# A change to a kernel

A Trainium2 kernel in Tile. Each change is traced through the code before it is run; then its result is given, and at the end why.

## The inputs

From the reference program:

~~~python
D_MODEL = 1024
BATCH = 1
SEQ = 512
DEPTH = 1
A_HEADS = 16
A_HEAD_DIM = 64
A_WIDTH = A_HEADS * A_HEAD_DIM
DILATED_PATTERNS = ((128, 1), (512, 4), (2048, 16))
N_BUCKETS = 32
MAX_EXACT = N_BUCKETS // 2
MAX_DISTANCE = 2048
M_HEADS = 4
M_WIDTH = 2 * D_MODEL
M_HEAD_DIM = M_WIDTH // M_HEADS
CONV_K = 4
QKV_BLOCK = 4
CHUNK = 64
EPS = 1e-6
N_IN = 4 * A_WIDTH + 3 * M_WIDTH + 2 * D_MODEL
SPLIT_POINTS = (A_WIDTH, 2 * A_WIDTH, 3 * A_WIDTH, 4 * A_WIDTH, 4 * A_WIDTH + M_WIDTH, 4 * A_WIDTH + 2 * M_WIDTH, 4 * A_WIDTH + 3 * M_WIDTH)
kernel_name = 'hybrid_dilated_attn_mlstm_gated'
_first_inputs = setup_inputs
_narrow_inputs = setup_inputs
~~~

The reference program's inputs, by name, type and shape:

~~~text
x: float32 [1, 512, 1024]
norm_in_g: float32 [1, 1024]
w_in: float32 [1, 1024, 12288]
gate_b: float32 [1, 2048]
conv_w: float32 [1, 4, 2048]
conv_b: float32 [1, 2048]
wq_m: float32 [1, 512, 4, 4]
wk_m: float32 [1, 512, 4, 4]
wv_m: float32 [1, 512, 4, 4]
w_if: float32 [1, 6144, 8]
b_if: float32 [1, 8]
head_norm_g: float32 [1, 2048]
skip_m: float32 [1, 2048]
w_pa: float32 [1, 1024, 1024]
w_pb: float32 [1, 2048, 1024]
w_out: float32 [1, 1024, 1024]
rel_bias: float32 [32, 16]
norm_out_g: float32 [1024]
~~~

## The kernel

This version passes the check below. Lines that stand in the diff are not repeated here, as marked.

~~~python
# ... lines 1 to 3 stand in the diff
import concourse.bass as bass
import concourse.tile as tile
from concourse import mybir
from concourse._compat import with_exitstack
F32 = mybir.dt.float32
F32R = mybir.dt.float32r
I32 = mybir.dt.int32
AF = mybir.ActivationFunctionType
OP = mybir.AluOpType
P = 128
T = 512
NT = T // P
D = 1024
NK = D // P
MW = 2048
NMT = MW // P
HEADS_A = 16
HEADS_M = 4
EPS = 1e-6
NEG = -1.0e30
# ... lines 24 to 54 stand in the diff
        PE.matmul(ps, ll, rh, start=False, stop=last)
    def rsqrt(v, n, name):
        y = small(name + "_y", n)
        t = small(name + "_t", n)
        V.tensor_scalar(y.bitcast(I32), v.bitcast(I32), -0.5, float(0x5F3759DF), op0=OP.mult, op1=OP.add)
        for _ in range(3):
            V.tensor_tensor(t, y, y, op=OP.mult)
            V.tensor_tensor(t, t, v, op=OP.mult)
            V.tensor_scalar(t, t, -0.5, 1.5, op0=OP.mult, op1=OP.add)
            V.tensor_tensor(y, y, t, op=OP.mult)
# ... lines 65 to 77 stand in the diff
        order += [a["win"][CZM + 4 * h + c] for c in range(4)]
        order += [a["wpb"][h, c] for c in range(4)]
    for p in range(HEADS_A // 2):
        if p % 2 == 0:
            order += [a["win"][CV + p], a["win"][CV + p + 1]]
        order += [a["win"][c + p] for c in (CQ, CK, CZA)]
    for d in range(NK):
        order += [a["win"][CG + d], a["win"][CG + NK + d]]
    order += [a["wpa"][d] for d in range(NK)]
# ... lines 87 to 96 stand in the diff
    def weights(ahead=NAHEAD):
        while len(ready) < min(len(order), used[0] + 1 + ahead):
            load_weights()
        used[0] += 1
# ... lines 101 to 107 stand in the diff
        V.tensor_scalar(ms, ss, 1.0 / D, EPS, op0=OP.mult, op1=OP.add)
        r = rsqrt(ms, 1, "rx")
        V.tensor_scalar(xin[t], xin[t], r, None, op0=OP.mult)
        xs.append(xin[t])
    xh, xl = [], []
    for k in range(NK):
        ps = sc_bank("xT")
        for t in range(NT):
            PE.transpose(ps[:, t * P:(t + 1) * P], xs[t][:, k * P:(k + 1) * P], ident)
        h = slot("xh", F32R)[:, :T]
        l = slot("xl", F32R)[:, :T]
        g = pc[:, PC_NG + k:PC_NG + k + 1]
        A.activation(h, ps, AF.Copy, scale=g)
        V.scalar_tensor_tensor(l, ps, g, h.bitcast(F32), op0=OP.mult, op1=OP.subtract)
        xh.append(h)
        xl.append(l)
    def proj_t(name):
        hi, lo = weights()
        ps = mm_bank(name)
        for k in range(NK):
            c = slice(k * P, (k + 1) * P)
            mm3(ps, hi[:, c], lo[:, c], xh[k], xl[k], k == 0, k == NK - 1)
        return ps
    def proj_n(name):
        hl = [weights(), weights(NAHEAD - 1)]
        for t in range(NT):
            ps = mm_bank(name)[:, :256]
            tt = slice(t * P, (t + 1) * P)
            for k in range(NK):
                hi, lo = hl[k // 4]
# ... lines 138 to 151 stand in the diff
        V.tensor_scalar(c, xm[:, 0:T], w(0), half[:, 64 + ct:65 + ct], op0=OP.mult, op1=OP.add)
        for j in range(1, 4):
            V.scalar_tensor_tensor(c, xm[:, j:j + T], w(j), c, op0=OP.mult, op1=OP.add)
        th = slot("cth")[:, :T]
        A.activation(th, c, AF.Tanh)
        V.scalar_tensor_tensor(c, th, 1.0, c, op0=OP.add, op1=OP.mult)
        return c
    def split(src, name, n=T):
        h = slot(name + "h", F32R)[:, :n]
        l = slot(name + "l", F32R)[:, :n]
        A.activation(h, src, AF.Copy)
        V.tensor_sub(l, src, h.bitcast(F32))
        return h, l
    ust = [[slot("ust", F32R)[:, :512].rearrange("p (c m) -> p c m", c=4) for _ in range(4)] for _ in range(2)]
    def fold_gates():
        for m in range(2):
            for q in range(4):
# ... lines 169 to 178 stand in the diff
            u = slot("usum")[:, :128].rearrange("p (c g) -> p c g", c=NMT)
            first = True
            for n in ns:
                for o in range(4):
                    if first:
                        V.tensor_copy(u, wrep[n][:, :, o, :])
                        first = False
                    else:
                        V.tensor_add(u, u, wrep[n][:, :, o, :])
            for q in range(4):
                for g in range(2):
                    src = u[:, 4 * q:4 * q + 4, 4 * g:4 * g + 4]
                    uh = ust[m][q][:, :, 32 * g:32 * g + 4]
                    V.tensor_copy(uh, src)
                    V.tensor_sub(ust[m][q][:, :, 64 + 32 * g:68 + 32 * g], src, uh.bitcast(F32))
    def block_mats(names, h):
# ... lines 195 to 201 stand in the diff
        bq, bk = block_mats(("bqt", "bkt"), h)
        ps = sc_bank("M")
        for c in range(4):
            cc = slice(c * P, (c + 1) * P)
            PE.matmul(ps[:, cc], bk[:, cc], bq[:, cc], start=True, stop=True)
        Mh, Ml = slot("Mh", F32R)[:, :512], slot("Ml", F32R)[:, :512]
        sc = 512.0 ** -0.5
# ... lines 209 to 216 stand in the diff
    for ct in range(NMT):
        h, c = divmod(ct, 4)
        ps = proj_t("xm")
        if c == 0:
            Mh, Ml = fold_qk(h)
            sps = [sc_bank("S") for _ in range(3)]
# ... lines 223 to 234 stand in the diff
        kh, kl = split(ps, "kp")
        mh, ml = split(m[:, 3:], "xm")
        if ct == 0:
            fold_gates()
        for i, (w, x) in enumerate(((1, mh), (1, ml), (0, ch), (0, cl))):
            PE.matmul(gps, ust[w][ct // 4][:, ct % 4, :], x, start=ct == 0 and i == 0,
                      stop=ct == NMT - 1 and i == 3)
        for j in range(NT):
            t0 = j * P
            q0 = min(t0, T - 256)
            b, o = ((0, 0), (1, 0), (2, 0), (2, 256))[j]
            ss = slice(t0, t0 + P)
            mm3(sps[b][:, o:o + T - q0], kh[:, ss], kl[:, ss], ch[:, q0:], cl[:, q0:], c == 0 and j < 3, c == 3 and j != 2)
        if c == 3:
            sr = wide("sraw")
            A.activation(sr[:, 0:512], sps[0], AF.Copy)
            A.activation(sr[:, 512:896], sps[1][:, :384], AF.Copy)
            A.activation(sr[:, 896:1152], sps[2][:, :256], AF.Copy)
            A.activation(sr[:, 1152:1280], sps[2][:, 384:], AF.Copy)
            sraw.append(sr)
    def row(name, dt=F32):
        return slot(name, dt)[:4, :T]
    s1, s2, li, f = row("s1"), row("s2"), row("li"), row("f")
    V.tensor_copy(s2, gps[96:100])
    V.tensor_add(f, gps[32:36], s2)
    V.tensor_scalar(f, f, bif[:, 1:2], None, op0=OP.add)
    V.tensor_copy(s1, gps[64:68])
    V.tensor_add(li, gps[0:4], s1)
    V.tensor_scalar(li, li, bif[:, 0:1], None, op0=OP.add)
    nab, ex, u1, lnu, d1, t1 = (row(n) for n in ("nab", "ex", "u1", "lnu", "d1", "t1"))
    V.scalar_tensor_tensor(nab, f, -1.0, f, op0=OP.mult, op1=OP.min)
    A.activation(ex, nab, AF.Exp)
    V.tensor_scalar(u1, ex, 1.0, None, op0=OP.add)
    A.activation(lnu, u1, AF.Ln)
    V.scalar_tensor_tensor(d1, u1, -1.0, ex, op0=OP.add, op1=OP.subtract)
    V.tensor_scalar(t1, ex, 0.5, -1.0, op0=OP.mult, op1=OP.add)
    V.tensor_mul(d1, d1, t1)
    V.tensor_add(lnu, lnu, d1)
    lf = row("lf")
    V.scalar_tensor_tensor(lf, f, 0.0, lnu, op0=OP.min, op1=OP.subtract)
    ones = row("ones")
    G.memset(ones, 1.0)
    bb, aa, AA, em = row("bb"), row("aa"), row("AA"), row("em")
    V.tensor_tensor_scan(bb, ones, lf, 0.0, op0=OP.mult, op1=OP.add)
    V.tensor_sub(aa, li, bb)
    V.tensor_tensor_scan(AA, aa, aa, 0.0, op0=OP.max, op1=OP.max)
    V.tensor_add(em, bb, AA)
    A.activation(em, em, AF.Exp, scale=-1.0)
    ps = sc_bank("aT")
    for t in range(NT):
# ... lines 285 to 298 stand in the diff
        th = [slot("tho")[:, :T] for _ in range(NT)]
        for c in range(2):
            for t, ps in proj_n("om"):
                A.activation(th[t][:, 256 * c:256 * c + 256], ps, AF.Tanh, scale=0.5)
        return th
    def silu2(ps, name):
        z = slot(name)[:, :T]
        A.activation(z, ps, AF.Tanh, scale=0.5)
        V.scalar_tensor_tensor(z, z, 1.0, ps, op0=OP.add, op1=OP.mult)
        return z
    def head(h):
        bv, = block_mats(("bv",), h)
        ps = sc_bank("Abc")
        PE.matmul(ps, sel[:, h, :], Ah, start=True, stop=False)
        PE.matmul(ps, sel[:, h, :], Al, start=False, stop=True)
        Abc = slot("Abc")[:, :T]
        A.activation(Abc, ps, AF.Copy)
        wh, wl = wide_t("Wh"), wide_t("Wl")
        sr = sraw[h]
        off = (0, 512, 896, 1152)
        for j in range(NT):
            t0 = j * P
            n = T - t0
            aj = aT[:, j, 0, h:h + 1]
            e = slot("E")[:, :n]
            V.scalar_tensor_tensor(e[:, :P], Abc[:, t0:t0 + P], aj, cmask, op0=OP.subtract, op1=OP.max)
            A.activation(e[:, :P], e[:, :P], AF.Exp, scale=-1.0)
            if n > P:
                A.activation(e[:, P:], Abc[:, t0 + P:], AF.Exp, scale=-1.0, bias=aj)
            oo = slice(off[j], off[j] + n)
            V.tensor_mul(e, sr[:, oo], e)
            A.activation(wh[:, oo], e, AF.Copy)
            V.tensor_sub(wl[:, oo], e, wh[:, oo].bitcast(F32))
# ... lines 332 to 338 stand in the diff
            ps = sc_bank("v")
            for c in range(4):
                cc = slice(c * P, (c + 1) * P)
                PE.matmul(ps[:, cc], xm[c][:, s * P:(s + 1) * P], bv[:, cc], start=True, stop=True)
            v1, v2 = slot("vh", F32R)[:, :514], slot("vl", F32R)[:, :514]
            G.memset(v1[:, 512:].bitcast(F32), 1.0)
            G.memset(v2[:, 512:].bitcast(F32), 0.0)
            A.activation(v1[:, :512], ps, AF.Copy)
            V.tensor_sub(v2[:, :512], ps, v1[:, :512].bitcast(F32))
            vh.append(v1)
            vl.append(v2)
        tho = gate_o(h)
        mv = small("mv", 8)
        rr = small("rr", 4)
        us = []
        for t in range(NT):
            pa = pv_bank("num")
            pb = pv_bank("num")
            for j in range(t + 1):
                tt = slice(off[j] + (t - j) * P, off[j] + (t - j + 1) * P)
                mm3(pa[:, :256], wh[:, tt], wl[:, tt], vh[j][:, :256], vl[j][:, :256], j == 0, j == t)
            for j in range(t + 1):
                tt = slice(off[j] + (t - j) * P, off[j] + (t - j + 1) * P)
                mm3(pb[:, :258], wh[:, tt], wl[:, tt], vh[j][:, 256:], vl[j][:, 256:], j == 0, j == t)
            u = tho[t]
            V.scalar_tensor_tensor(u[:, :256], tho[t][:, :256], 1.0, pa[:, :256], op0=OP.add, op1=OP.mult)
            V.scalar_tensor_tensor(u[:, 256:], tho[t][:, 256:], 1.0, pb[:, :256], op0=OP.add, op1=OP.mult)
            V.tensor_scalar(rr[:, t:t + 1], pb[:, 256:257], 2.0, None, op0=OP.mult)
            bs = small("bs", 6)
            V.bn_stats(bs, u)
            V.bn_aggr(mv[:, 2 * t:2 * t + 2], bs)
            us.append(u)
        V.scalar_tensor_tensor(rr, rr, -1.0, rr, op0=OP.mult, op1=OP.max)
        V.scalar_tensor_tensor(rr, aT[:, :, 1, h], 2.0, rr, op0=OP.mult, op1=OP.max)
        V.reciprocal(rr, rr)
        va = small("va", 4)
        V.tensor_mul(va, mv.rearrange("p (t w) -> p t w", w=2)[:, :, 1], rr)
        V.tensor_mul(va, va, rr)
        V.tensor_scalar(va, va, EPS, None, op0=OP.add)
        rs = rsqrt(va, 4, "rh")
        V.tensor_mul(rs, rs, rr)
        for t in range(NT):
            V.tensor_scalar(us[t], us[t], mv[:, 2 * t:2 * t + 1], rs[:, t:t + 1], op0=OP.subtract, op1=OP.mult)
        z = [silu2(proj_t("zm"), "zm") for c in range(4)]
# ... lines 383 to 389 stand in the diff
            ct = 4 * h + c
            ps = sc_bank("hT")
            for t in range(NT):
                PE.transpose(ps[:, t * P:(t + 1) * P], us[t][:, c * P:(c + 1) * P], ident)
            V.scalar_tensor_tensor(sx[c], ps, hs[:, ct:ct + 1], sx[c], op0=OP.mult, op1=OP.add)
            V.tensor_mul(z[c], sx[c], z[c])
            h_, l_ = split(z[c], "y")
            yh.append(h_)
            yl.append(l_)
        for dp in range(4):
            hi, lo = weights()
            for dd in range(2):
                d = 2 * dp + dd
                ps = mm_bank("ym")
                for c in range(4):
                    cc = slice(c * 256 + dd * P, c * 256 + (dd + 1) * P)
                    mm3(ps, hi[:, cc], lo[:, cc], yh[c], yl[c], c == 0, c == 3)
                if h == 0:
                    ym[d] = slot("ymacc")[:, :T]
                    A.activation(ym[d], ps, AF.Copy)
# ... lines 410 to 430 stand in the diff
        if h == 0:
            fr = rel_rows()
    yaf = []
    vv = None
    for p in range(HEADS_A // 2):
        if p % 2 == 0:
            vv = []
            for t, ps in proj_n("va"):
                v = slot("va", F32R)[:, :512].rearrange("p (h w c) -> p h w c", h=4, w=2)
                src = ps.rearrange("p (h c) -> p h c", h=4)
                A.activation(v[:, :, 0, :], src, AF.Copy, scale=0.5)
                V.scalar_tensor_tensor(v[:, :, 1, :], src, 0.5, v[:, :, 0, :].bitcast(F32),
                                       op0=OP.mult, op1=OP.subtract)
                vv.append(v)
        qps = proj_t("qa")
        qh = [slot("qh", F32R)[:, :T] for _ in range(2)]
        ql = [slot("ql", F32R)[:, :T] for _ in range(2)]
        for w in range(2):
            src = qps[64 * w:64 * w + 64]
            for o in (0, 64):
                A.activation(qh[w][o:o + 64], src, AF.Copy, scale=0.125)
            for o in (0, 64):
                V.scalar_tensor_tensor(ql[w][o:o + 64], src, 0.125, qh[w][64 * w:64 * w + 64].bitcast(F32),
                                       op0=OP.mult, op1=OP.subtract)
        kps = proj_t("ka")
        kk = [slot("kk", F32R)[:, :T] for _ in range(2)]
        for w in range(2):
            src = kps[64 * w:64 * w + 64]
            o, o2 = 64 * w, 64 - 64 * w
            A.activation(kk[w][o:o + 64], src, AF.Copy)
            V.tensor_sub(kk[w][o2:o2 + 64], src, kk[w][o:o + 64].bitcast(F32))
        z = silu2(proj_t("za"), "za")
        ya = slot("ya")[:, :T]
        tmp = slot("yt")[:, :T]
# ... lines 465 to 472 stand in the diff
                n = P * (i + 1)
                N = max(n, 256)
                ps = sc_bank("sa")
                qq = slice(i * P, (i + 1) * P)
                PE.matmul(ps[:, :N], qh[w][:, qq], kk[w][:, :N], start=True, stop=False)
                PE.matmul(ps[:, :N], ql[w][:, qq], kk[w][:, :N], start=False, stop=True)
                s = pt[:, P * (i * (i + 1) // 2):][:, :n]
                mx, sm = small("mx", 1), small("sm", 1)
                V.tensor_tensor_reduce(s, ps[:, :n], tb[:, 512 - n:], op0=OP.add, op1=OP.min, scale=-1.0,
                                       scalar=3.0e38, accum_out=mx)
                A.activation(s, s, AF.Exp, scale=-1.0, bias=mx, accum_out=sm)
                V.reciprocal(sm, sm)
                V.tensor_scalar(s, s, sm, None, op0=OP.mult)
                pr.append(s)
            po = pv_bank("pv")
            pth, ptl = wide_t("pTh"), wide_t("pTl")
            off = (0, 512, 896, 1152)
            for j in range(NT):
                t0 = j * P
                q0 = min(t0, T - 256)
                ps = sc_bank("pT")
                for i in range(j, NT):
                    PE.transpose(ps[:, i * P:(i + 1) * P], pr[i][:, t0:t0 + P], ident)
                th, tl = pth[:, off[j]:off[j] + T - q0], ptl[:, off[j]:off[j] + T - q0]
                if q0 < t0:
                    G.memset(th[:, :t0 - q0].bitcast(F32), 0.0)
                    G.memset(tl[:, :t0 - q0].bitcast(F32), 0.0)
                A.activation(th[:, t0 - q0:], ps[:, t0:], AF.Copy)
                V.tensor_sub(tl[:, t0 - q0:], ps[:, t0:], th[:, t0 - q0:].bitcast(F32))
                lv = vv[j][:, 2 * (p % 2) + w].rearrange("p w c -> p (w c)")
                PE.matmul(po[:, q0:], lv, th, start=j == 0, stop=False)
                PE.matmul(po[:, q0:], lv, tl, start=False, stop=j == NT - 1)
            o, o2 = 64 * w, 64 - 64 * w
            A.activation(tmp[o:o + 64], po[o2:o2 + 64], AF.Copy)
            V.tensor_add(ya[o:o + 64], po[o:o + 64], tmp[o:o + 64])
        V.tensor_mul(ya, ya, z)
        yaf.append(ya)
    ga = []
    for d in range(NK):
        for g in range(2):
            ps = proj_t("gate")
            th = slot("thg")[:, :T]
            A.activation(th, ps, AF.Tanh, scale=0.5, bias=hs[:, 32 + 8 * g + d:33 + 8 * g + d])
            if g == 0:
# ... lines 517 to 524 stand in the diff
        hi, lo = weights()
        ps = mm_bank("ya")
        for c in range(NK):
            cc = slice(c * P, (c + 1) * P)
            mm3(ps, hi[:, cc], lo[:, cc], yah[c], yal[c], c == 0, c == NK - 1)
        V.scalar_tensor_tensor(ga[d], ga[d], 1.0, ps, op0=OP.add, op1=OP.mult)
        V.tensor_add(ga[d], ga[d], ym[d])
        h_, l_ = split(ga[d], "mg")
# ... lines 533 to 540 stand in the diff
            wl_ = wide_t("woh"), wide_t("wol")
        else:
            wl_ = None
        pieces = []
        for c in range(2):
            cc = slice(512 * c, 512 * c + 512)
            if wl_ is None:
                pieces.append(split(raw[:, cc], "wo"))
            else:
                A.activation(wl_[0][:, cc], raw[:, cc], AF.Copy)
                V.tensor_sub(wl_[1][:, cc], raw[:, cc], wl_[0][:, cc].bitcast(F32))
                pieces.append((wl_[0][:, cc], wl_[1][:, cc]))
        woh.append([x[0] for x in pieces])
# ... lines 554 to 561 stand in the diff
            ps = mm_bank("out")
            for d in range(NK):
                mm3(ps, mh[d][:, tt], ml[d][:, tt], woh[d][c], wol[d][c], d == 0, d == NK - 1)
            V.scalar_tensor_tensor(xr[:, cc], ps, 0.5, xr[:, cc], op0=OP.mult, op1=OP.add)
            junk = slot("junk")[:, :T]
            A.activation(junk, xr[:, cc], AF.Square, accum_out=sq[:, c:c + 1])
        ms = small("mso", 1)
        V.tensor_add(ms, sq[:, 0:1], sq[:, 1:2])
        V.tensor_scalar(ms, ms, 1.0 / D, EPS, op0=OP.mult, op1=OP.add)
        r = rsqrt(ms, 1, "ro")
# ... lines 572 to 579 stand in the diff
NWIDE = 4
NWT = 4
def _bucket(dist):
    with np.errstate(divide="ignore"):
        d = np.maximum(dist, 16).astype(np.float32) / np.float32(16)
        large = 16 + (np.log(d) / np.float32(math.log(2048 / 16)) * np.float32(16)).astype(np.int32)
    return np.where(dist < 16, dist, np.minimum(large, 31))
def _constants():
    j = np.arange(640)
    dist = 511 - j
    ok = (dist >= 0) & (j < 639)
    count = (ok & (dist <= 128)).astype(np.int64) + (ok & (dist % 4 == 0)) + (ok & (dist % 16 == 0))
    lnmask = np.where(count > 0, np.log(np.maximum(count, 1)), NEG).astype(np.float32)
    b = _bucket(np.clip(dist, 0, 511))
    onehot = (np.arange(32)[:, None] == b[None, :]).astype(np.float32)
    s, t = np.arange(P)[:, None], np.arange(P)[None, :]
    return {
        "onehot": onehot,
        "lnmask": np.ascontiguousarray(np.broadcast_to(lnmask, (16, 640))),
        "ident": np.eye(P, dtype=np.float32),
        "cmask": np.where(t < s, BIG, 0.0).astype(np.float32),
        "sel": np.ascontiguousarray(np.broadcast_to(np.eye(4, dtype=np.float32)[:, :, None], (4, 4, P))),
    }
def _layouts(i):
    def cols(v, n):
        return v.reshape(n, P).T
    w = i["w_in"][0]
    tform = w.reshape(NK, P, 96, P).transpose(2, 1, 0, 3).reshape(96, P, 1024)
    nform = w.reshape(2, 4, P, 48, 256).transpose(3, 0, 2, 1, 4).reshape(96, P, 1024)
    win = tform.copy()
    for c0, c1 in ((CV, CZA), (COM, CG)):
        win[c0:c1] = nform[c0:c1]
    pc = np.concatenate([
        cols(i["norm_in_g"][0], NK),
        i["conv_w"][0].reshape(4, NMT, P).transpose(2, 1, 0).reshape(P, 64),
        cols(i["conv_b"][0], NMT), cols(i["head_norm_g"][0], NMT), cols(i["skip_m"][0], NMT),
        cols(i["gate_b"][0], NMT)], axis=1)
    def blockdiag(m, transposed):
        o = np.zeros((NMT, 32, 4, 32, 4), m.dtype)
        m = m.reshape(NMT, 32, 4, 4)
        for g in range(32):
            o[:, g, :, g, :] = m[:, g].transpose(0, 2, 1) if transposed else m[:, g]
        return o.reshape(HEADS_M, 4, P, P).transpose(0, 2, 1, 3).reshape(HEADS_M, P, 512)
    mats = (i["wq_m"][0], i["wk_m"][0], i["wv_m"][0])
    brow = np.stack([m.reshape(NMT, P, 4).transpose(1, 0, 2) for m in mats], axis=1)
    wrep = np.repeat(i["w_if"][0].reshape(3, NMT, 32, 1, 32), 4, axis=3).reshape(3, NMT, P, 4, 8)
    wrep = wrep.transpose(0, 2, 1, 3, 4)
    return {
        "x": i["x"][0],
        "win": win,
        "wpb": i["w_pb"][0].reshape(4, 4, P, 4, 256).transpose(0, 3, 2, 1, 4).reshape(4, 4, P, 1024),
        "wpa": i["w_pa"][0].reshape(NK, P, NK, P).transpose(2, 1, 0, 3).reshape(NK, P, 1024),
        "w_out": i["w_out"][0],
        "pc": pc,
        "bqt": blockdiag(mats[0], True),
        "bkt": blockdiag(mats[1], True),
        "bv": blockdiag(mats[2], False),
        "brow": brow,
        "wrep": wrep,
        "bif": i["b_if"][0].reshape(2, 4).T,
        "rel_bias": i["rel_bias"],
        "norm_out_g": i["norm_out_g"],
    }
def kernel(**inputs):
    import concourse.bacc as _bacc
    from concourse.bass_utils import run_bass_kernel_spmd as _run
    host = {k: np.asarray(v) for k, v in inputs.items()}
    feeds = {**_layouts(host), **_constants()}
    nc = _bacc.Bacc("TRN2", target_bir_lowering=False, num_devices=1)
    arrays, aps = {}, {}
    for name, v in feeds.items():
        v = np.ascontiguousarray(v)
        arrays[f"in_{name}_dram"] = v
        aps[name] = nc.dram_tensor(f"in_{name}_dram", v.shape, mybir.dt.from_np(v.dtype), kind="ExternalInput").ap()
    out = nc.dram_tensor("out_0_dram", (T, D), F32, kind="ExternalOutput").ap()
    with tile.TileContext(nc) as tc:
        hybrid_layer(tc, aps, out)
    r = _run(nc, [arrays], core_ids=[0])
    return r.results[0]["out_0_dram"].reshape(1, T, D)
~~~

## The check

Each version is built for the chip and then run in the instruction-level simulator with its race detector on. The run must end, and the outputs must be finite and agree with the reference within bounds. A version can fail by a data race, a semaphore race, a deadlock, NaN or inf, wrong values, a read of memory that it has not written, or a refusal by the build. The simulator fills memory that was never written with NaN and refuses most reads of bytes that still belong to an earlier tile. Tile gives a tile its slot at its first write; tiles of one tag take their slots in the order in which the code first writes them, while other ready work may be reordered; a deadlock over slots is found when the kernel is built.

## Change 1, to the kernel above

~~~diff
--- before.py
+++ after.py
@@ -1,3 +1,4 @@
+import heapq
 import math
 from contextlib import ExitStack
 import numpy as np
@@ -24,31 +25,254 @@
 BIG = 1.0e30
 CQ, CK, CV, CZA, CXM, CZM, COM, CG = 0, 8, 16, 24, 32, 48, 64, 80
 PC_NG, PC_CW, PC_CB, PC_HG, PC_SK, PC_GB, PC_N = 0, 8, 72, 88, 104, 120, 136
+class Buf:
+    def __init__(self, make, tag, row, psum=False):
+        self.make, self.tag, self.row, self.psum = make, tag, row, psum
+        self.real, self.left, self.log = None, 0, []
+    def get(self):
+        if self.real is None:
+            self.real = self.make()
+        return self.real
+class View:
+    def __init__(self, buf, shadow, chain=()):
+        self.buf, self.shadow, self.chain = buf, shadow, chain
+    def then(self, f):
+        return View(self.buf, f(self.shadow), self.chain + (f,))
+    def get(self):
+        x = self.buf.get()
+        for f in self.chain:
+            x = f(x)
+        return x
+    def __getitem__(self, key):
+        return self.then(lambda x: x[key])
+    def rearrange(self, *a, **k):
+        return self.then(lambda x: x.rearrange(*a, **k))
+    def to_broadcast(self, s):
+        return self.then(lambda x: x.to_broadcast(s))
+    def bitcast(self, d):
+        return self.then(lambda x: x.bitcast(d))
+    @property
+    def cols(self):
+        return math.prod(self.shadow.shape[1:])
+    def box(self):
+        ap = self.shadow.ap
+        if self.buf.psum:
+            return 0, 1, 0, 1
+        if self.buf.row is None:
+            o = self.shadow.offset
+            return 0, 1, o, o + 1 + sum(s * (n - 1) for s, n in ap)
+        p, f = divmod(self.shadow.offset, self.buf.row)
+        return p, p + ap[0][1], f, f + 1 + sum(s * (n - 1) for s, n in ap[1:])
+class Op:
+    def __init__(self, eng, fn, args, kw, prio):
+        self.eng, self.fn, self.args, self.kw, self.prio = eng, fn, args, kw, prio
+        self.need, self.users, self.allocs = set(), [], []
+        self.ready = 0.0
+class Recorder:
+    ENGINES = ("tensor", "vector", "scalar", "gpsimd", "sync")
+    def __init__(self, nc, base):
+        self.nc, self.base, self.ops = nc, base, []
+        self.caps, self.order = {}, {}
+        self.ahead = 0
+    def engine(self, name):
+        rec = self
+        class Proxy:
+            def __getattr__(self, fn):
+                return lambda *a, **k: rec.add(name, fn, a, k)
+        return Proxy()
+    def buf(self, make, shape, dt, tag=None, cap=1, psum=False, dram=False):
+        steps, s = [], 1
+        for n in reversed(shape):
+            steps.insert(0, [s, n])
+            s *= n
+        shadow = bass.AP(tensor=self.base, offset=0, ap=steps)
+        if dt != F32:
+            shadow = shadow.bitcast(dt)
+        if tag is not None:
+            self.caps[tag] = cap
+        return View(Buf(make, tag, None if dram else s // shape[0], psum), shadow)
+    def add(self, eng, fn, args, kw):
+        op = Op(eng, fn, args, kw, len(self.ops) - self.ahead)
+        ins = [x for x in (*args[1:], *(v for k, v in kw.items() if k != "accum_out")) if isinstance(x, View)]
+        outs = [x for x in (args[0], kw.get("accum_out")) if isinstance(x, View)]
+        for v in ins:
+            self.depend(op, v, False)
+        for v in outs:
+            self.depend(op, v, True)
+        op.bufs = {v.buf for v in (*ins, *outs)}
+        for b in op.bufs:
+            b.left += 1
+        op.cost, op.after = self.cost(op, ins, outs)
+        self.ops.append(op)
+    def depend(self, op, v, write):
+        b, (p0, p1, f0, f1) = v.buf, v.box()
+        if not b.log and b.tag is not None:
+            assert write
+            op.allocs.append(b)
+            self.order.setdefault(b.tag, []).append(b)
+        keep = []
+        for e in b.log:
+            o, w, q0, q1, g0, g1 = e
+            if o is not op and (w or write) and p0 < q1 and q0 < p1 and f0 < g1 and g0 < f1:
+                op.need.add(o)
+                if write and p0 <= q0 and q1 <= p1 and f0 <= g0 and g1 <= f1:
+                    continue
+            keep.append(e)
+        keep.append((op, write, p0, p1, f0, f1))
+        b.log = keep
+    @staticmethod
+    def cost(op, ins, outs):
+        if not outs:
+            return 60, 100
+        out, n = outs[0], outs[0].cols
+        src = ins[0] if ins else out
+        if op.fn == "dma_start":
+            return 60, 0
+        if op.eng == "tensor":
+            if op.fn == "transpose":
+                return 4 * 64 / 2.4 if n > 8 else 27, 250
+            rate = 1 if src.shadow.dtype == F32R else 4
+            if rate == 1 and n < 256:
+                return 213, 250
+            return max(rate * n / 2.4, 213 if rate == 4 else 0), 250
+        if op.eng == "scalar":
+            extra = sum(93 for k in ("scale", "bias") if isinstance(op.kw.get(k), View))
+            extra += 93 if "accum_out" in op.kw else 0
+            return 0.833 * n + (50 if src.buf.psum else 93) + extra, 140
+        if op.eng == "gpsimd":
+            return 2.0 * n + 40 if op.fn != "memset" else 0.9 * n + 30, 140
+        fast = op.fn in ("tensor_scalar", "tensor_copy", "memset") and not src.buf.psum
+        per = 0.52 if fast else 1.04
+        if op.fn in ("bn_stats",):
+            n = src.cols
+        if op.fn == "reciprocal":
+            per = 6.25
+        if op.fn == "tensor_tensor_scan":
+            per = 2.08
+        return per * n + 68, 140
+    def issue(self, reserve):
+        todo = {}
+        for op in self.ops:
+            op.users, op.ready = [], 0.0
+            todo[op] = len(op.need)
+        for op in self.ops:
+            for o in op.need:
+                o.users.append(op)
+        free = dict(self.caps)
+        left = {b: b.left for op in self.ops for b in op.bufs}
+        pending = {t: list(bs) for t, bs in self.order.items()}
+        ready = {e: [] for e in self.ENGINES}
+        idle = {e: 0.0 for e in self.ENGINES}
+        link, hw = 0.0, 0.0
+        events, seq, done = [], 0, []
+        def at(t, kind, what):
+            nonlocal seq
+            seq += 1
+            heapq.heappush(events, (t, seq, kind, what))
+        def room(op):
+            for b in op.allocs:
+                earlier = pending[b.tag].index(b)
+                if free[b.tag] < 1 + min(earlier, reserve.get(b.tag, 1 << 30)):
+                    return False
+            return True
+        for op in self.ops:
+            if not todo[op]:
+                at(0.0, "ready", op)
+        while events:
+            now = events[0][0]
+            while events and events[0][0] <= now:
+                _, _, kind, what = heapq.heappop(events)
+                if kind == "ready":
+                    heapq.heappush(ready[what.eng], (what.prio, id(what), what))
+                elif kind == "free":
+                    free[what.tag] += 1
+            for e in self.ENGINES:
+                if idle[e] > now or not ready[e]:
+                    continue
+                blocked, op = [], None
+                while ready[e]:
+                    x = heapq.heappop(ready[e])
+                    if room(x[2]):
+                        op = x[2]
+                        break
+                    blocked.append(x)
+                    if len(blocked) > 40:
+                        break
+                for x in blocked:
+                    heapq.heappush(ready[e], x)
+                if op is None:
+                    continue
+                for b in op.allocs:
+                    free[b.tag] -= 1
+                    pending[b.tag].remove(b)
+                done.append(op)
+                op.start = now
+                end = now + op.cost
+                idle[e] = end
+                at(end, "idle", e)
+                seen = end + op.after
+                if e == "sync":
+                    shape = next(x.shadow.shape for x in op.args if isinstance(x, View))
+                    hw = max(hw, now) + 450
+                    begin = max(link, hw + 650)
+                    link = begin + max(math.prod(shape) * 4 / 359, 64)
+                    seen = link + 900
+                for u in op.users:
+                    lag = 0 if e == u.eng == "tensor" else op.after
+                    u.ready = max(u.ready, seen if e == "sync" else end + lag)
+                    todo[u] -= 1
+                    if not todo[u]:
+                        at(max(u.ready, now), "ready", u)
+                for b in op.bufs:
+                    left[b] -= 1
+                    if not left[b] and b.tag is not None:
+                        at(seen, "free", b)
+        if len(done) < len(self.ops):
+            return None
+        return max(idle.values()), done
+    def run(self, reserves):
+        best = None
+        for r in reserves:
+            got = self.issue(r)
+            if got is not None and (best is None or got[0] < best[0]):
+                best = got
+        for op in best[1]:
+            a = [x.get() if isinstance(x, View) else x for x in op.args]
+            k = {n: x.get() if isinstance(x, View) else x for n, x in op.kw.items()}
+            getattr(getattr(self.nc, op.eng), op.fn)(*a, **k)
+        return best[0]
 @with_exitstack
 def hybrid_layer(ctx, tc, a, out):
     nc = tc.nc
-    V, A, PE, G = nc.vector, nc.scalar, nc.tensor, nc.gpsimd
+    R = Recorder(nc, a["win"].tensor)
+    V, A, PE, G, SP = (R.engine(e) for e in ("vector", "scalar", "tensor", "gpsimd", "sync"))
     cpool = ctx.enter_context(tc.tile_pool(name="const", bufs=1))
     upool = ctx.enter_context(tc.tile_pool(name="slots", bufs=1))
     wpool = ctx.enter_context(tc.tile_pool(name="weights", bufs=1))
     spool = ctx.enter_context(tc.tile_pool(name="small", bufs=1))
     dpool = ctx.enter_context(tc.tile_pool(name="dram", bufs=1, space=bass.MemoryType.DRAM))
     psum = ctx.enter_context(tc.tile_pool(name="psum", bufs=1, space=bass.MemoryType.PSUM))
-    def slot(name, dt=F32, p=P, n=516):
-        return upool.tile([p, n], dt, name=name, tag="u", bufs=NSLOT)
-    def bank(tag, name, bufs):
-        return psum.tile([P, 512], F32, name=name, tag=tag, bufs=bufs)
+    def tile_of(pool, shape, dt, name, tag, cap, psum=False):
+        return R.buf(lambda: pool.tile(shape, dt, name=name, tag=tag, bufs=cap), shape, dt, tag, cap, psum)
+    def slot(name, dt=F32):
+        return tile_of(upool, [P, 516], dt, name, "u", NSLOT)
     def mm_bank(name):
-        return bank("mm", name, 2)
+        return tile_of(psum, [P, 512], F32, name, "mm", 2, True)
     def sc_bank(name):
-        return bank("x", name, 6)
+        return tile_of(psum, [P, 512], F32, name, "x", 6, True)
     pv_bank = sc_bank
-    def wide(name, dt=F32, n=1280):
-        return upool.tile([P, n], dt, name=name, tag="w1280", bufs=NWIDE)
-    def wide_t(name, n=1408):
-        return upool.tile([P, n], F32R, name=name, tag="w1408", bufs=NWT)
+    def wide(name, dt=F32):
+        return tile_of(upool, [P, 1280], dt, name, "w1280", NWIDE)
+    def wide_t(name):
+        return tile_of(upool, [P, 1408], F32R, name, "w1408", NWT)
     def small(name, n):
-        return spool.tile([P, n], F32, name=name, tag=name, bufs=3)
+        return tile_of(spool, [P, 8], F32, name, "small", NSMALL)[:, :n]
+    def const(name, shape, dt=F32):
+        return R.buf(lambda: cpool.tile(shape, dt, name=name), shape, dt)
+    def raw_chunk(name, p=P):
+        return tile_of(wpool, [P, 1024], F32, name, "raw", NRAW)[:p]
+    def dram(name, shape):
+        return R.buf(lambda: dpool.tile(shape, F32, name=name), shape, F32, dram=True)
     def mm3(ps, lh, ll, rh, rl, first, last):
         PE.matmul(ps, lh, rh, start=first, stop=False)
         PE.matmul(ps, lh, rl, start=False, stop=False)
@@ -65,13 +289,13 @@
         return y
     xin = []
     for t in range(NT):
-        xt = wpool.tile([P, D], F32, name="xin", tag="raw", bufs=NRAW)
-        nc.sync.dma_start(xt, a["x"][t * P:(t + 1) * P, :])
+        xt = raw_chunk("xin")
+        SP.dma_start(xt, a["x"][t * P:(t + 1) * P, :])
         xin.append(xt)
-    ident = cpool.tile([P, P], F32, name="ident")
-    nc.scalar.dma_start(ident, a["ident"])
-    pc = cpool.tile([P, PC_N], F32, name="pc")
-    nc.scalar.dma_start(pc, a["pc"])
+    ident = const("ident", [P, P], F32)
+    SP.dma_start(ident, a["ident"])
+    pc = const("pc", [P, PC_N], F32)
+    SP.dma_start(pc, a["pc"])
     order = [a["win"][CXM + c] for c in range(NMT)]
     for h in range(HEADS_M):
         order += [a["win"][COM + 4 * h + c] for c in range(4)]
@@ -87,10 +311,10 @@
     ready = []
     used = [0]
     def load_weights():
-        raw = wpool.tile([P, 1024], F32, name="raw", tag="raw", bufs=NRAW)
-        nc.sync.dma_start(raw, order[len(ready)])
-        hi = wpool.tile([P, 1024], F32R, name="whi", tag="whi", bufs=NHL)
-        lo = wpool.tile([P, 1024], F32R, name="wlo", tag="wlo", bufs=NHL)
+        raw = raw_chunk("raw")
+        SP.dma_start(raw, order[len(ready)])
+        hi = tile_of(wpool, [P, 1024], F32R, "whi", "whi", NHL)
+        lo = tile_of(wpool, [P, 1024], F32R, "wlo", "wlo", NHL)
         A.activation(hi, raw, AF.Copy)
         V.tensor_sub(lo, raw, hi.bitcast(F32))
         ready.append((hi, lo))
@@ -101,7 +325,7 @@
         return ready[used[0] - 1]
     xs = []
     for t in range(NT):
-        sq = wpool.tile([P, 1024], F32, name="sq", tag="whi", bufs=NHL)
+        sq = tile_of(wpool, [P, 1024], F32, "sq", "whi", NHL)
         ss = small("ss", 1)
         A.activation(sq, xin[t], AF.Square, accum_out=ss)
         ms = small("ms", 1)
@@ -138,14 +362,14 @@
                 c = slice((k % 4) * 256, (k % 4 + 1) * 256)
                 mm3(ps, xh[k][:, tt], xl[k][:, tt], hi[:, c], lo[:, c], k == 0, k == NK - 1)
             yield t, ps
-    half = cpool.tile([P, 96], F32, name="half")
+    half = const("half", [P, 96], F32)
     V.tensor_scalar(half[:, 0:80], pc[:, PC_CW:PC_CW + 80], 0.5, None, op0=OP.mult)
-    hs = cpool.tile([P, 48], F32, name="hs")
+    hs = const("hs", [P, 48], F32)
     V.tensor_scalar(hs, pc[:, PC_HG:PC_HG + 48], 0.5, None, op0=OP.mult)
-    cmask = cpool.tile([P, P], F32, name="cmask")
-    nc.scalar.dma_start(cmask, a["cmask"])
-    bif = cpool.tile([4, 2], F32, name="bif")
-    nc.scalar.dma_start(bif, a["bif"])
+    cmask = const("cmask", [P, P], F32)
+    SP.dma_start(cmask, a["cmask"])
+    bif = const("bif", [4, 2], F32)
+    SP.dma_start(bif, a["bif"])
     def conv_silu(xm, ct):
         c = slot("conv")[:, :T]
         w = lambda j: half[:, ct * 4 + j:ct * 4 + j + 1]
@@ -169,10 +393,10 @@
                 G.memset(ust[m][q].bitcast(F32), 0.0)
         wrep = []
         brow = slot("brow")[:, :192].rearrange("p (n c o) -> p n c o", n=3, o=4)
-        nc.scalar.dma_start(brow, a["brow"])
+        SP.dma_start(brow, a["brow"])
         for n in range(3):
             w = slot("wrep")[:, :512].rearrange("p (c o g) -> p c o g", c=NMT, o=4)
-            nc.scalar.dma_start(w, a["wrep"][n])
+            SP.dma_start(w, a["wrep"][n])
             V.tensor_mul(w, w, brow[:, n, :, :, None].to_broadcast([P, NMT, 4, 8]))
             wrep.append(w)
         for m, ns in ((0, (0, 1)), (1, (2,))):
@@ -195,7 +419,7 @@
         out_ = []
         for n in names:
             b = slot(n)[:, :512]
-            nc.sync.dma_start(b, a[n][h])
+            SP.dma_start(b, a[n][h])
             out_.append(b)
         return out_
     def fold_qk(h):
@@ -209,8 +433,8 @@
         A.activation(Mh, ps, AF.Copy, scale=sc)
         V.scalar_tensor_tensor(Ml, ps, sc, Mh.bitcast(F32), op0=OP.mult, op1=OP.subtract)
         return Mh, Ml
-    xmd = dpool.tile([NMT, P, T], F32, name="xmd")
-    sxd = dpool.tile([NMT, P, T], F32, name="sxd")
+    xmd = dram("xmd", [NMT, P, T])
+    sxd = dram("sxd", [NMT, P, T])
     gps = pv_bank("gates")
     sps = None
     sraw = []
@@ -223,12 +447,12 @@
         m = slot("xm")[:, :T + 3]
         G.memset(m[:, 0:3], 0.0)
         A.activation(m[:, 3:], ps, AF.Copy)
-        nc.scalar.dma_start(xmd[ct], m[:, 3:])
+        SP.dma_start(xmd[ct], m[:, 3:])
         xc = conv_silu(m, ct)
         ch, cl = split(xc, "xc")
         s = slot("sx")[:, :T]
         V.tensor_scalar(s, xc, hs[:, 16 + ct:17 + ct], None, op0=OP.mult)
-        nc.scalar.dma_start(sxd[ct], s)
+        SP.dma_start(sxd[ct], s)
         ps = sc_bank("kp")
         cc = slice(c * P, (c + 1) * P)
         mm3(ps, Mh[:, cc], Ml[:, cc], ch, cl, True, True)
@@ -285,14 +509,14 @@
         tt = slice(t * P, (t + 1) * P)
         PE.transpose(ps[:, 8 * t:8 * t + 4], aa[:, tt], ident[:4, :4])
         PE.transpose(ps[:, 8 * t + 4:8 * t + 8], em[:, tt], ident[:4, :4])
-    aT = cpool.tile([P, NT, 2, 4], F32, name="aT")
+    aT = const("aT", [P, NT, 2, 4], F32)
     V.tensor_copy(aT.rearrange("p t w h -> p (t w h)"), ps[:, :32])
     Ah, Al = row("Ah", F32R), row("Al", F32R)
     A.activation(Ah, AA, AF.Copy)
     V.tensor_sub(Al, AA, Ah.bitcast(F32))
-    selr = cpool.tile([4, 4, P], F32, name="selr")
-    nc.scalar.dma_start(selr, a["sel"])
-    sel = cpool.tile([4, 4, P], F32R, name="sel")
+    selr = const("selr", [4, 4, P], F32)
+    SP.dma_start(selr, a["sel"])
+    sel = const("sel", [4, 4, P], F32R)
     V.tensor_copy(sel, selr)
     ym = [None] * NK
     def gate_o(h):
@@ -332,7 +556,7 @@
         xm = []
         for c in range(4):
             x_ = slot("xmr")[:, :T]
-            nc.sync.dma_start(x_, xmd[4 * h + c])
+            SP.dma_start(x_, xmd[4 * h + c])
             xm.append(x_)
         vh, vl = [], []
         for s in range(NT):
@@ -383,7 +607,7 @@
         sx = []
         for c in range(4):
             x_ = slot("sxr")[:, :T]
-            nc.sync.dma_start(x_, sxd[4 * h + c])
+            SP.dma_start(x_, sxd[4 * h + c])
             sx.append(x_)
         yh, yl = [], []
         for c in range(4):
@@ -410,21 +634,21 @@
                 else:
                     V.tensor_add(ym[d], ym[d], ps)
     def rel_rows():
-        onehot = wpool.tile([32, 640], F32, name="onehot", tag="raw", bufs=NRAW)
-        nc.scalar.dma_start(onehot, a["onehot"])
-        relb = cpool.tile([32, HEADS_A], F32, name="relb")
-        nc.scalar.dma_start(relb, a["rel_bias"])
-        lnm = wpool.tile([16, 640], F32, name="lnm", tag="raw", bufs=NRAW)
-        nc.scalar.dma_start(lnm, a["lnmask"])
-        frow = wpool.tile([16, 640], F32, name="frow", tag="raw", bufs=NRAW)
+        onehot = raw_chunk("onehot", 32)[:, :640]
+        SP.dma_start(onehot, a["onehot"])
+        relb = const("relb", [32, HEADS_A], F32)
+        SP.dma_start(relb, a["rel_bias"])
+        lnm = raw_chunk("lnm", 16)[:, :640]
+        SP.dma_start(lnm, a["lnmask"])
+        frow = raw_chunk("frow", 16)[:, :640]
         for c0 in (0, 320):
             ps = sc_bank("frow")[:16, :320]
             PE.matmul(ps, relb, onehot[:, c0:c0 + 320], start=True, stop=True)
             V.tensor_add(frow[:, c0:c0 + 320], ps, lnm[:, c0:c0 + 320])
-        fd = dpool.tile([16, 640], F32, name="fd")
-        nc.scalar.dma_start(fd, frow)
-        fr = dpool.tile([16, P, 640], F32, name="fr")
-        nc.scalar.dma_start(fr, fd[:, None, :].to_broadcast([16, P, 640]))
+        fd = dram("fd", [16, 640])
+        SP.dma_start(fd, frow)
+        fr = dram("fr", [16, P, 640])
+        SP.dma_start(fr, fd[:, None, :].to_broadcast([16, P, 640]))
         return fr
     for h in range(HEADS_M):
         head(h)
@@ -465,8 +689,8 @@
         for w in range(2):
             hd = 2 * p + w
             tb = slot("tb")[:, :512]
-            nc.sync.dma_start(tb, bass.AP(tensor=fr.tensor, offset=fr.offset + hd * P * 640 + 127,
-                                          ap=[[639, P], [1, 512]]))
+            SP.dma_start(tb, fr[hd].then(lambda r: bass.AP(tensor=r.tensor, offset=r.offset + 127,
+                                                           ap=[[639, P], [1, 512]])))
             pt = wide("p")
             pr = []
             for i in range(NT):
@@ -517,8 +741,8 @@
                 ga.append(th)
             else:
                 V.scalar_tensor_tensor(ym[d], th, 1.0, ym[d], op0=OP.add, op1=OP.mult)
-    go = cpool.tile([P, D], F32, name="go")
-    nc.sync.dma_start(go, a["norm_out_g"][None, :].to_broadcast([P, D]))
+    go = const("go", [P, D], F32)
+    SP.dma_start(go, a["norm_out_g"][None, :].to_broadcast([P, D]))
     mh, ml, woh, wol = [], [], [], []
     yah, yal = zip(*[split(y, "ya") for y in yaf])
     for d in range(NK):
@@ -533,8 +757,8 @@
         mh.append(h_)
         ml.append(l_)
     for d in range(NK):
-        raw = wpool.tile([P, 1024], F32, name="raw", tag="raw", bufs=NRAW)
-        nc.sync.dma_start(raw, a["w_out"][d * P:(d + 1) * P, :])
+        raw = raw_chunk("raw")
+        SP.dma_start(raw, a["w_out"][d * P:(d + 1) * P, :])
         if d < 2:
             wl_ = wide("woh", F32R), wide("wol", F32R)
         elif d < 4:
@@ -554,8 +778,8 @@
         wol.append([x[1] for x in pieces])
     for t in range(NT):
         tt = slice(t * P, (t + 1) * P)
-        xr = wpool.tile([P, D], F32, name="xr", tag="raw", bufs=NRAW)
-        nc.sync.dma_start(xr, a["x"][tt, :])
+        xr = raw_chunk("xr")
+        SP.dma_start(xr, a["x"][tt, :])
         sq = small("sq2", 2)
         for c in range(2):
             cc = slice(512 * c, 512 * c + 512)
@@ -572,8 +796,11 @@
         for c in range(2):
             cc = slice(512 * c, 512 * c + 512)
             V.scalar_tensor_tensor(xr[:, cc], xr[:, cc], r, go[:, cc], op0=OP.mult, op1=OP.mult)
-            nc.sync.dma_start(out[tt, cc], xr[:, cc])
-NSLOT = 52
+            SP.dma_start(out[tt, cc], xr[:, cc])
+    with tc.manual_schedule():
+        print("predicted", R.run([{"u": k, "mm": 0, "x": 2, "small": 8} for k in (0, 4, 8, 16, 64)]))
+NSMALL = 40
+NSLOT = 51
 NRAW = 4
 NHL = 4
 NAHEAD = 2
~~~

### Trace

Step 1. The diff, in order.
- `import heapq`; classes `Buf`, `View`, `Op` and `Recorder`: engine calls are recorded, ordered by a simulated clock, then emitted.
- `hybrid_layer`: V, A, PE, G, SP become proxies; tiles become lazy Views. Tags: `u` (NSLOT), `w1280` (4), `w1408` (4), `raw` (4), `whi`/`wlo`, `small` (40 × 8 floats), PSUM `mm` (2) and `x` (6).
- Every DMA moves to the SP queue; xin, sq, onehot, lnm, frow and xr go through `raw_chunk` or `tile_of`.
- Constants and the DRAM tiles xmd, sxd, fd, fr become untagged buffers.
- The `tb` load builds its AP from `fr[hd]`.
- The end calls `R.run` with five reserves under `tc.manual_schedule()`; NSLOT goes from 52 to 51.

Step 2. Are the operands still the same bytes? `View.get` replays the slices on the real tile. For `tb`, `fr[hd]` adds hd·128·640, then 127: the old offset. Its last element is 127 + 639·127 + 511 = 81791, inside the 81920 of that head. `small(name, n)` slices `[:, :n]` of 8 columns; the widest request is 8 (`mv`). These close.

Step 3. Is the dependency test sound for data? `depend` walks the log and adds `op.need.add(o)` when either access writes and the boxes overlap. An entry is dropped only when the new write covers it, so order survives transitively. PSUM boxes are always `0, 1, 0, 1`, so a whole bank counts as one cell and accumulation chains stay in recorded order: sps[2] keeps j = 2 (start) before j = 3 (no start). DRAM boxes use flat offsets: `xmd[ct]` spans 65536 elements and the later read of `xmd[4 * h + c]` overlaps it. No order is lost for bytes that overlap.

Step 4. Space: `small` costs 40 × 32 = 1280 bytes, `u` loses a slot, and the other tags keep their sizes. No growth, so no sum is needed.

Step 5. Where is a slot charged? In `depend`:
`if not b.log and b.tag is not None:` then `op.allocs.append(b)`.
The charge goes to the access that is recorded first. At emission, however, `Buf.get` calls `self.make()` at whichever access is emitted first, and Tile gives the slot at the first write. Does something force the recorded first access to be issued first? Only `op.need`, and that comes from overlapping boxes. A second write to a disjoint part of the same tile has no edge to the first, and `room(op)` loops over `op.allocs`, which is empty for it, so it returns True. The question is whether such writes exist and can run early.

Step 6. Candidates: `m` (memset of [0:3], activation of [3:]); `v1`/`v2` (memset of [512:514], then [0:512]); `qh[w]` and `ql[w]` (partitions 0-63 and 64-127); `sr`, `wh`, `pth`, `ptl` (column pieces). For most of them the later write still needs its input from a nearby PSUM bank, so it runs only a little early. A memset has no input at all. The memsets in the attention loop are the ones to run by hand.

Step 7. `pth` for one head, with `off = (0, 512, 896, 1152)`:
- j = 0: t0 = 0, q0 = 0, th is columns [0:512]. No memset; `A.activation(th[:, t0 - q0:], ...)` is the first recorded access and takes the charge.
- j = 1: t0 = q0 = 128, columns [512:896]. No memset.
- j = 2: t0 = q0 = 256, columns [896:1152]. No memset.
- j = 3: t0 = 384, q0 = 256, columns [1152:1408]. `if q0 < t0:` holds, and `G.memset(th[:, :t0 - q0].bitcast(F32), 0.0)` writes [1152:1280]; `tl` likewise.
Against the log, [1152:1280] overlaps none of [0:512], [512:896], [896:1152]. So `op.need` is empty, `op.allocs` is empty, and `issue` puts the op in the queue with `at(0.0, "ready", op)`. There are 16 heads × 2 = 32 such memsets, each on a different tile of tag `w1408`.

Step 8. When does the gpsimd queue take them? Selection is by `prio`, skipping blocked ops until `len(blocked) > 40`. Ahead of them stand the charged memsets: 16 for `xm`, 8 for `ust`, 1 for `ones`, 32 for `v1`/`v2`, 57 in all. As soon as 17 of the 57 have issued, at most 40 can be blocked, so the scan reaches the 32 whenever the rest are blocked. Can the charged ones all issue first without blocking? The 57 need 57 `u` slots and `NSLOT = 51`, and the v tiles are released only by head 0 and later heads. So the queue must run out of room with v memsets still pending, and then the uncharged memsets go, back to back. They land long before attention head 0, and before the last v memsets.

Step 9. What does the emitted program ask of Tile? `done` holds all 32 memsets on the gpsimd queue before the remaining v memsets. Each calls `get()`, so 32 tiles of `w1408` are first written there, with `bufs=cap` = 4. The recorder still counts those slots as free, because the charge sits on the j = 0 activations. At most four of these memsets get a slot. The fifth waits for the release of an earlier holder. If that is a pTh or pTl tile, its release needs that head's transposes, copies and `PE.matmul(po...)`, all emitted later. If it is `wh` or `wl` of a mLSTM head, its release needs that head's matmuls over `vh`/`vl`.

Step 10. Does the wait close into a cycle? The four pTh/pTl holders are finished only by attention work. The PE, Vector and Scalar streams hold the mLSTM heads' work, and those heads need v memsets that stand behind the fifth memset on gpsimd. The Trainium skill gives the GpSimd queue as strict FIFO. Also `wh`, `wl` need `w1408` slots that the early tiles hold until attention. So memset 5 waits for attention, attention for earlier work in the same streams, and that work for memsets behind memset 5. No reserve changes this, since `w1408` is in none of the dictionaries and the memsets never consult `room`.

Step 11. Could reordering rescue it? Tiles of one tag are first written in the order the code writes them, and that order now has 32 pTh/pTl tiles early. What `manual_schedule` does inside is not printed, but no slot assignment fits 32 live tiles in 4.

Step 12. Other places, briefly. The same gap lets `ql[1][64:128]` issue when `ql[1][0:64]` is blocked on `u`, overfilling by one: possible only. If every reserve stalled, `best[1]` on None would raise; with 64 the order is nearly the recorded one, so a schedule should emerge. The DMAs moved to SP keep legal operands.

Step 13. Weighing. The uncharged memsets on `w1408` apply under every reserve and are met when slots are assigned, before any value is computed. Data dependencies hold, so races or wrong values would come only after. The forecast is a slot deadlock found during the build.

Verdict before the run: it deadlocks (chance of passing: 9 in 100).

### Result

The version deadlocked.

~~~text
DeadlockException: Deadlock detected!
Tile pTh_939 (needed by I-940, InstMemset from kernel.py::242) is waiting for a slot of tag 'w1408' of pool 'slots' (bufs=4); all of that tag's slots are held by pTh_925, pTh_931, pTl_928, pTl_936.
If the tiles on a line above must be live at the same time, raise bufs= for their tag or give some of them another tag.
  line 882, in kernel: with tile.TileContext(nc) as tc:
~~~

## Trying a fix

Steps 5 to 10 found it: pTh_939, needed by memset I-940, is step 9's fifth early tile, and pTh_925, pTh_931, pTl_928 and pTl_936 hold all four w1408 slots. A repair must make each tile's charged access precede its others.

~~~diff
--- before.py
+++ after.py
@@ -29,5 +29,5 @@
     def __init__(self, make, tag, row, psum=False):
         self.make, self.tag, self.row, self.psum = make, tag, row, psum
-        self.real, self.left, self.log = None, 0, []
+        self.real, self.left, self.log, self.first = None, 0, [], None
     def get(self):
         if self.real is None:
@@ -111,4 +111,7 @@
             op.allocs.append(b)
             self.order.setdefault(b.tag, []).append(b)
+            b.first = op
+        elif b.first is not None and b.first is not op:
+            op.need.add(b.first)
         keep = []
         for e in b.log:
~~~

Every later access of a tagged tile now needs the charged one, so emission never holds more tiles than the recorder counted, also for ql, sr and wh. The edges point backwards in the record, so they form no cycle. Space is unchanged. The risk is a reordered schedule: mm and x are not reserved strictly, so all five reserves might stall and best stay None, or a fault hidden by the deadlock might show. A pass seems likely. Chance of passing: 80 in 100.

The patched version passed the check.

The run confirms that the deadlock is gone, that some reserve yields a complete schedule and that no second fault shows; it does not tell which reserve won, and the patched version was not run on a chip. The patch cures the fault. It gives up emitting any disjoint write, such as an input-free memset, ahead of its tile's charged write. Untagged buffers need no such edge, since they are charged no slot.

## Why change 1 failed

The rule that decides: the instruction that a recorder charges for a slot must be emitted before every other access to that tile, or its count is not the one that Tile meets. It comes from `depend`, `Buf.get` and the stated slot at the first write. Before the change no second count existed: Tile's own scheduler ordered these memsets and gave their tiles slots.

On a chip. The build stops while the instructions are being ordered, so no program exists and nothing reaches a chip.

The trace in hindsight. The forecast was right. Step 7 decided it, with the empty `need` and `allocs` of the j = 3 memsets; steps 5 and 9 supply the mechanism, and the message confirms the tag, the four holders and a memset as the fifth.

Step 8 is false in "So the queue must run out of room with v memsets still pending" as a conclusion from 57 tiles and 51 slots: the slots of the 16 `xm` tiles return during the projection loop. What blocks the charged memsets also includes the reserve test in `room`.

Step 9 is false for half of the tiles in "the charge sits on the j = 0 activations": the first recorded access of `ptl` is `V.tensor_sub(tl[:, t0 - q0:], ...)`, so its charge sits there.

Step 10 is false in "the memsets never consult `room`": `room(x[2])` is called, and returns True over an empty list.

The place of all 32 memsets before the remaining v memsets (steps 8 to 11) is not shown by the message, which names five tiles. Step 11 admits that `manual_schedule` is unseen. Step 12's doubt whether every reserve stalls is answered by the failing run too: memset I-940 was emitted, and `run` emits only when some reserve gave a complete order; its doubt about `ql` is met by the same edge.

To carry over. Where a scheduler written in the kernel charges a slot at the first recorded access but creates the tile at the first emitted one, check that the charged one is emitted before every other access to that tile, either by a dependency or by charging whichever access is issued first. Disjoint writes without inputs, such as a memset of padding columns, are the first to slip ahead.
